# A change to a kernel

A Trainium2 kernel in Tile. Each change is traced through the code before it is run; then its result is given, and at the end why.

## The inputs

From the reference program:

~~~python
D_MODEL = 1024
BATCH = 1
SEQ = 512
DEPTH = 1
N_META = 16
EPS = 1e-6
ATT_HEADS = 8
ATT_HEAD_DIM = 64
ATT_WIDTH = ATT_HEADS * ATT_HEAD_DIM
Q_BLOCK = 128
HGRN_HEADS = 8
HGRN_K = 128
HGRN_V = 128
HGRN_KEY_WIDTH = HGRN_HEADS * HGRN_K
HGRN_WIDTH = HGRN_HEADS * HGRN_V
HGRN_CHUNK = 64
N_GROUPS = 4
EXPERTS_PER_GROUP = 8
N_EXPERTS = N_GROUPS * EXPERTS_PER_GROUP
TOP_K = 2
EXPERT_FF = 512
MOE_BLOCK = 128
IN_SIZES = (ATT_WIDTH, ATT_WIDTH, ATT_WIDTH, ATT_HEADS, HGRN_KEY_WIDTH, HGRN_KEY_WIDTH, HGRN_WIDTH, HGRN_WIDTH, D_MODEL, D_MODEL)
IN_WIDTH = sum(IN_SIZES)
D_FF = 2816
FOURIER_GROUPS = 8
FOURIER_GROUP_DIM = 64
D_FOURIER = FOURIER_GROUPS * FOURIER_GROUP_DIM
D_SCONV = 512
SCONV_WIDTH = 3
DN_HEADS = 4
DN_HEAD_DIM = 128
D_DN = DN_HEADS * DN_HEAD_DIM
DN_CONV_WIDTH = 3
CHUNK = 64
N_BRANCH = 3
PROJ_SIZES = (D_FOURIER, 3 * D_SCONV, 3 * D_DN, D_DN, 2 * DN_HEADS, 2 * DN_HEADS, N_BRANCH * D_MODEL)
_drawn_inputs = setup_inputs
def setup_inputs(seed=0):
    out = dict(first_inputs(seed))
    for name, value in second_inputs(seed + 1).items():
        if name != "x":
            out[name + "_2"] = value
    return out
def setup_inputs(seed=0):
    import zlib
    import numpy as np
    out = dict(_drawn_inputs(seed))
    spreads = {}
    factors = {'hgrn_norm_w': 3.416, 'b_router_group': 6.093, 'b_router_expert': 4.662, 'dn_norm_2': 3.91}
    for name, (base, spread) in spreads.items():
        noise = np.random.default_rng([zlib.crc32(name.encode()), seed]).standard_normal(out[name].shape)
        drawn = base * np.exp(spread * noise) if base else spread * noise
        out[name] = jnp.asarray(drawn.astype(out[name].dtype))
    for name, factor in factors.items():
        out[name] = (out[name] * factor).astype(out[name].dtype)
    return out
~~~

## The kernel

This version passes the check below. Parts that the changes do not touch are left out, as marked.

~~~python
import numpy as np
from contextlib import ExitStack
from collections import deque
from itertools import chain
import concourse.bass as bass
import concourse.tile as tile
from concourse import mybir
F32 = mybir.dt.float32
F32R = mybir.dt.float32r
I32 = mybir.dt.int32
U8 = mybir.dt.uint8
BF = mybir.dt.bfloat16
AF = mybir.ActivationFunctionType
OP = mybir.AluOpType
AX = mybir.AxisListType
PSUM = bass.MemoryType.PSUM
P = 128
D = 1024
KT = D // P
NM = 16
S = 512
NT = S // P
T = NM + S
HT = T // 2
# ... lines 25 to 27 left out
NE = 32
# ... lines 29 to 49 left out
def fourier_tables():
    n = np.arange(HT)[None, :]
    tok = np.zeros((P, 2, 5, HT))
    for r in range(2):
        t = 2 * np.arange(HT)[:, None] + r
        a = 2.0 * np.pi * ((t * n) % T) / T
        for j, f in enumerate((np.cos(a), -np.sin(a))):
# ... lines 57 to 61 left out
    ch = np.zeros((P, 2, P))
    for j, f in enumerate((np.cos(a), np.sin(a))):
        for g in (0, 64):
            ch[g : g + 64, j, g : g + 64] = f / np.sqrt(T * 64.0)
    return tok.astype(np.float32), ch.astype(np.float32)
def shape_constants():
# ... lines 68 to 70 left out
    f = {
        "ident": (p == c),
        "ones": np.ones((P, P)),
# ... lines 74 to 91 left out
    for d in (f, fm, fd):
        off, cols, n = {}, [], 0
        for k, v in d.items():
            v = np.asarray(v, np.float32)
            off[k] = (n, v.shape[1])
            cols.append(v)
            n += v.shape[1]
        arrays.append(np.ascontiguousarray(np.concatenate(cols, 1)))
        offs.append(off)
    return arrays, offs
class Builder:
# ... lines 103 to 108 stand in the diff
        if kw.get("space") is not bass.MemoryType.DRAM:
            kw.setdefault("reuse_waits", "tile")
        return (es or self.es).enter_context(self.tc.tile_pool(name=name, bufs=bufs, **kw))
    def nm(self, s):
        self.uid += 1
        return f"{s}_{self.uid}"
    def t(self, pool, shape, dt=F32, tag=None, name=None):
        n = name or tag
        return pool.tile(list(shape), dt, tag=tag or name, name=self.nm(n))
    def dump(self, name, ap, view=None):
        if name in self.dbg:
            dst = self.dbg[name]
            self.nc.sync.dma_start(view(dst) if view else dst, ap)
# ... lines 122 to 124 left out
        self.C = {}
# ... lines 126 to 152 left out
    def constants(self, pool, j):
        src = self.io[f"consts{j}"]
        ct = self.t(pool, tuple(src.shape), name=f"consts{j}")
        self.nc.sync.dma_start(ct, src)
        for k, (a, w) in self.io["const_off"][j].items():
            self.C[k] = ct[:, a : a + w]
    def banks(self, g, x, s):
# ... lines 160 to 162 left out
        self.ps = self.pool("psum", 1, self.pes, space=PSUM)
    def ptile(self, tag, shape):
        return self.ps.tile(shape, F32, tag=tag, name=self.nm(tag), bufs=self.nb[tag])
# ... lines 166 to 169 left out
    def p1(self):
        return self.ptile("s", [P, 512])
    def ln_exp_table(self, after):
        nc = self.nc
        with self.tc.issue_after(after.ins):
# ... lines 175 to 184 left out
    def after(self, i, j):
        self.tc.add_manual_dep(
            i.ins, j.ins.name, mybir.DependencyInfo(mybir.DependencyClass.NoSync, mybir.DependencyReason.DATA), reason="table")
    def act(self, *args, **kw):
        i = self.nc.scalar.activation(*args, **kw)
        self.after(i, self.table)
        self.last_table_use = i
        return i
# ... lines 193 to 195 left out
    def slab(self, src, r0, kt, c0, ncol, pool=None, share=False):
        nc = self.nc
        wp = pool or self.wp
        def v(x):
            return x[:, : kt * ncol].rearrange("p (k c) -> p k c", k=kt)
        raw = v(wp.tile([P, self.WF], F32, tag="raw", name=self.nm("raw"), bufs=2 if pool else self.raws))
        hi = v(self.t(wp, (P, self.WF), F32R, tag="whi"))
        lo = v(self.t(wp, (P, self.WF), F32R, tag="wlo"))
        nc.sync.dma_start(raw, src[r0 : r0 + kt * P, c0 : c0 + ncol].rearrange("(k p) c -> p k c", p=P))
        self.parts = [], []
        step = max(1, 1024 // ncol)
        for a in range(0, kt, step):
            b = min(kt, a + step)
            self.parts[0].append(nc.scalar.copy(hi[:, a:b], raw[:, a:b]))
            lo_engine = nc.gpsimd if share and (a or share == 2) else nc.vector
            self.parts[1].append(lo_engine.tensor_tensor(lo[:, a:b], raw[:, a:b], hi[:, a:b].bitcast(F32), OP.subtract))
        return hi, lo
    def mm3(self, outs, w, kt, c0, m, x, slices):
        self.run(self.mm3_steps(outs, w, kt, c0, m, x, slices))
    @staticmethod
    def run(steps):
        for _ in steps:
            pass
    def mm3_steps(self, outs, w, kt, c0, m, x, slices, step=2):
# ... lines 220 to 222 left out
        if self.late_low and self.late_low.pop(0):
            for n, (ww, xx) in enumerate(((wh, xh), (wh, xl), (wl, xh))):
                for k in range(kt):
                    for o, (a, b) in zip(outs, slices):
                        nc.tensor.matmul(o, ww[:, k, c0 : c0 + m], xx[:, k, a:b], start=k == 0 and n == 0, stop=k == kt - 1 and n == 2)
            return
        for k in range(kt):
            if k and k % step == 0:
# ... lines 231 to 237 stand in the diff
    def split(self, hi, lo, src):
        return self.nc.scalar.copy(hi, src), self.nc.vector.tensor_tensor(lo, src, hi.bitcast(F32), OP.subtract)
    def gemm(self, src, r0, kt, c0, ncols, x, full, evac, slabw=256, big=False):
        slabw = min(slabw, self.WF // kt)
        for s0 in range(0, ncols, slabw):
            wd = min(slabw, ncols - s0)
            w = self.slab(src, r0, kt, c0 + s0, wd)
            for m in range(0, wd, P):
                self.tile_mm(w, kt, m, x, full, lambda ap: evac((s0 + m) // P, ap), big)
    def slabs(self, src, r0, kt, c0, ncols):
        wd = min(ncols, self.WF // kt // P * P)
        nxt = self.slab(src, r0, kt, c0, wd)
        for s0 in range(0, ncols, wd):
            w = nxt
            for m in range(0, wd, P):
                if m + P == wd and s0 + wd < ncols:
                    nxt = self.slab(src, r0, kt, c0 + s0 + wd, wd)
                yield w, m, (s0 + m) // P
    def tile_mm(self, w, kt, m, x, full, evac, big=False):
        self.run(self.tile_steps(w, kt, m, x, full, evac, big))
    def tile_steps(self, w, kt, m, x, full, evac, big=False):
        if full:
            p = self.pg()
            yield from self.mm3_steps([p[:, 0, :HT], p[:, 1, :HT]], w, kt, m, P, x, [(0, HT), (HT, T)])
            evac(p[:, :, :HT])
        else:
            p = self.pg()[:, 0] if big else self.p1()
            n = x[0].shape[-1]
            yield from self.mm3_steps([p[:, :]], w, kt, m, P, x, [(n - S, n)])
            evac(p[:, :])
# ... lines 268 to 271 left out
    def block1(self, mix_es, h2es):
        nc, tc, io = self.nc, self.tc, self.io
        with ExitStack() as es:
# ... lines 275 to 282 left out
            with ExitStack() as e2:
                tp = self.pool("b1n", 2, e2)
                xt = tp.tile([P, KT, T], F32, tag="xt", name="xt", bufs=1)
                def load(j):
                    (a, b), = self.cols(T, j)
# ... lines 288 to 291 left out
                tiles = self.slabs(io["w_in"], 0, KT, 2568, 1024)
                tiles = chain([next(tiles)], tiles)
# ... lines 294 to 298 left out
            with ExitStack() as e2:
                self.mixers(e2, es, tiles)
# ... lines 301 to 305 left out
    def norm_split(self, tp, h, wcol, x, half):
        nc = self.nc
        (a, b), = self.cols(T, half)
        t = lambda tag: self.t(tp, (P, b - a), tag=tag)
        ss = t("ss")
        nc.scalar.activation(ss, h[:, 0, a:b], AF.Square)
        for k in range(1, KT):
            sq = t("sq")
            nc.scalar.activation(sq, h[:, k, a:b], AF.Square)
# ... lines 315 to 317 left out
        nc.tensor.matmul(p, self.C["ones"], ss, start=True, stop=False)
        nc.tensor.matmul(p, self.C["ones"], sq, start=False, stop=True)
        r = t("r")
        self.act(r, p, AF.Ln, scale=1.0 / D, bias=self.eps)
        self.act(r, r, AF.Exp, scale=-0.5)
# ... lines 323 to 327 left out
    def interleave(a, b, ratio):
        end = object()
        acc = 0.0
        while next(a, end) is not end:
# ... lines 332 to 336 left out
    def mixers(self, es, oes, tiles):
        nc, io, u = self.nc, self.io, self.u
# ... lines 339 to 345 left out
        two_ = [(next(tiles), self.pg()) for _ in range(2)]
        for j, cs in enumerate(self.cols(T)):
# ... lines 348 to 351 left out
        for w, c, m in tiles:
# ... lines 353 to 356 left out
        self.filled, self.hg, self.at, self.late = set(), {}, {}, None
# ... lines 358 to 360 left out
        some = lambda n: [self.gate_item(*g) for _, g in zip(range(n), gates)]
# ... lines 362 to 370 left out
        def hgrn():
            for j in range(4):
                need(("h", j))
                yield from self.hgrn_pair(hw, 2 * j, *self.hg[j])
                self.heads = 2 * j + 2
        def att():
            for j in range(4):
                while ("a", j) not in self.filled:
                    yield
                yield from self.att_pair(self.aw, j, *self.at[j])
# ... lines 381 to 384 left out
        while cores:
            for c in list(cores):
                if next(c, end) is end:
# ... lines 388 to 401 left out
    def filler(self, items):
        items = list(items)
        def load():
            for i, (f, src, key, ok) in enumerate(items):
                if ok():
                    items.pop(i)
                    return f, key, self.slab(*src)
        nxt = load()
        while nxt:
            f, key, w = nxt
            nxt = load()
            yield from f(w)
# ... lines 414 to 418 left out
    def gate_item(self, n, m):
        nc = self.nc
        def ev(p):
# ... lines 422 to 426 left out
            self.act(e, e, AF.Exp, scale=-1.0)
            self.act(e, e, AF.Ln, bias=1.0)
            nc.gpsimd.tensor_tensor(x, x, e, OP.subtract)
            def end():
                i = self.act(x, x, AF.Exp)
# ... lines 432 to 434 left out
        return lambda w: self.tile_steps(w, KT, 0, self.u, False, ev, True), self.w_tile((4616, 5640, 6664)[n] + m * P), ("g", n, m), lambda: True
    def flush(self, after=None):
        end, self.late = self.late, None
        if end:
            i = end()
            if after:
                self.after(i, after)
    def att_items(self, j):
# ... lines 443 to 445 left out
        def tile(shape, tag, full, ev):
            def f(w):
                x = self.t(self.aw, shape, tag=tag)
                st.append(x)
                return self.tile_steps(w, KT, 0, self.u, full, lambda p: ev(x, p), not full)
            return f
        return [
            (tile((P, S), "qa", False, lambda x, p: nc.scalar.mul(x, p, 0.125)), self.w_tile(j * P), None, ok),
            (tile((P, T), "ka", True, lambda x, p: nc.scalar.copy(self.two(x), p)), self.w_tile(512 + j * P), None, ok),
            (tile((P, 5, P), "va", True, lambda x, p: self.to_token_major(self.hq, p, x, 0)), self.w_tile(1024 + j * P), ("a", j), ok),
        ]
    def hgrn_items(self, hq, j):
# ... lines 458 to 460 left out
        for kind, c0 in ((0, 1544), (1, 3592)):
            for m in (0, 1):
                def f(w, kind=kind, m=m):
# ... lines 464 to 466 left out
                    if kind == 0:
                        ev = lambda p: nc.scalar.mul(x[:, m], p, float(np.float32(128 ** -0.5)))
                    else:
                        ev = lambda p: self.to_token_major(hq, p, x, m)
                    return self.tile_steps(w, KT, 0, self.u, kind == 1, ev, kind == 0)
                items.append((f, self.w_tile(c0 + 256 * j + m * P), ("h", j) if kind and m else None, lambda: self.heads >= 2 * j - 2))
        return items
    def att_setup(self, ap_, es):
        nc, io, C, V = self.nc, self.io, self.C, self.V
# ... lines 476 to 479 left out
        with ExitStack() as e2:
            fp = self.pool("attf", 1, e2)
            z = yield from self.few_rows(fp, io["w_in"][:, 1536:1544], 8, self.u)
# ... lines 483 to 485 left out
            self.act(az, az, AF.Exp, scale=-1.0)
            self.act(az, az, AF.Ln, bias=1.0)
            nc.vector.scalar_tensor_tensor(z, z, 0.0, az, OP.min, OP.subtract)
# ... lines 489 to 511 left out
    def att_out(self, xp):
# ... lines 513 to 520 left out
        for w, c, m in self.slabs(self.io["w_attn_out"], 0, 4, 0, D):
# ... lines 522 to 524 left out
            def ev(p):
# ... lines 526 to 544 left out
        nc, C, cd, ct = self.nc, self.C, self.cd, self.ct
# ... lines 546 to 617 left out
        nc, C, V = self.nc, self.C, self.V
# ... lines 619 to 725 left out
            nc.tensor.matmul(pn[:, :], C["ones"], sq, start=True, stop=True)
# ... lines 727 to 730 left out
    def block1_out(self, es):
        nc, io = self.nc, self.io
# ... lines 733 to 735 left out
        for w, c, m in self.slabs(io["w_hgrn_out"], 0, KT, 0, D):
# ... lines 737 to 740 left out
            def ev(p):
# ... lines 742 to 744 left out
            if m == KT - 1:
                first = self.slab(io["w_o"], 0, 1, 0, D)
# ... lines 747 to 750 left out
        raw = self.t(self.mr, (P, 2, D), tag="raw")
# ... lines 752 to 754 left out
        hi = self.mw.tile([P, D], F32R, tag="whi", name=self.nm("whi"), bufs=HL)
# ... lines 756 to 764 left out
        return self.t(pool, (P, 2, D), tag="raw")
# ... lines 766 to 785 left out
    def proj_residual(self, first):
        nc, io, h2 = self.nc, self.io, self.h2
# ... lines 788 to 792 left out
        def slab(k):
            if not k:
                return [a[:, 0] for a in first]
            if not raws:
                raws.extend(self.raw_slabs(io["w_o"][k * P : min(k + 2, KT) * P]))
            return self.split_slab(raws.pop(0))
# ... lines 799 to 822 left out
    def pow_rstd(self, dst, ss, scale=1.0 / D):
# ... lines 824 to 838 left out
    def route(self, rp):
        nc, io, C, V = self.nc, self.io, self.C, self.V
# ... lines 841 to 858 left out
        T, Lg, Lt, ca, cb, sq, fac, hi, lo, cl, st = ([] for _ in range(11))
# ... lines 860 to 902 left out
        add = self.adds
# ... lines 904 to 944 left out
        last = tt(keyg, key0.rearrange("p a b -> p (a b)").unsqueeze(1).to_broadcast([P, 8, 2 * NT]),
# ... lines 946 to 966 left out
        for n, src in enumerate((key0, gates)):
# ... lines 968 to 987 left out
        nc, C = self.nc, self.C
# ... lines 989 to 1018 left out
    def experts(self, es, early, routing):
        nc, io, C = self.nc, self.io, self.C
        self.mr3 = self.pool("moer3", RAWS3, es, side="right")
        xp = self.pool("ex", 2, es, side="right")
        self.nraw, self.held, self.wants, self.pe = 0, {}, deque(), None
# ... lines 1024 to 1076 left out
        for pr in range(NE // 2):
            last = pr == NE // 2 - 1
            ph = self.pg()
            def first(a, b):
# ... lines 1081 to 1100 left out
            with self.in_order():
                first(KT - 2, KT)
            if pr % 2:
                sx = sxn if not last else None
# ... lines 1105 to 1114 left out
            nc.scalar.activation(hs, hv[0], AF.Silu)
            nc.vector.tensor_tensor(hs, hs, hv[1], OP.mult)
            with self.in_order():
                for _ in range(3):
# ... lines 1119 to 1135 left out
        for _ in range(2 * NT):
            with self.in_order():
                next(units)
    def overflow(self):
        nc, tc, io, C = self.nc, self.tc, self.io, self.C
        tt, ts, stt = nc.vector.tensor_tensor, nc.vector.tensor_scalar, nc.vector.scalar_tensor_tensor
        count = nc.values_load(self.maxcount[0:1, 0:1], min_val=0, max_val=S)
        a, b, w, y = (x[:, r] for x in [self.raw_tile() for _ in range(2)] for r in range(2))
# ... lines 1144 to 1149 left out
        with tc.If(count > CAP):
# ... lines 1151 to 1156 left out
            with tc.For_i(CAP, count, CAP):
# ... lines 1158 to 1162 left out
                with tc.For_i(0, NE, 1) as e:
                    ts(kb, kr, base, None, OP.subtract)
# ... lines 1165 to 1185 left out
                    nc.scalar.activation(hu, ph[:ROWS, 0], AF.Silu)
# ... lines 1187 to 1206 left out
    def enter(self, xt, tp, rs, split):
# ... lines 1208 to 1210 left out
        add = self.adds
        act, dve = [], []
        def squares(x, n, i):
            return nc.scalar.activation(tp.tile([P, D], BF, tag="sq", name=self.nm("sq"), bufs=1), x, AF.Square, accum_out=col(ss, n, i))
# ... lines 1215 to 1244 left out
    def meta2(self):
# ... lines 1246 to 1253 left out
        for k in range(KT):
            nc.tensor.matmul(p[:, :NM], self.C["ones"], x[:, k], start=k == 0, stop=k == KT - 1)
# ... lines 1256 to 1261 left out
    def to_features(self, src, i, put):
        pt = self.pg()
        for k in range(KT):
            self.nc.tensor.transpose(pt[:, k // 4, (k % 4) * P : (k % 4 + 1) * P], src[:, k * P : (k + 1) * P], self.C["ident"])
        return [put(4 * a, pt[:, a].rearrange("p (k t) -> p k t", k=4)) for a in range(2)]
    def enter_steps(self, h, x, xt, rs):
        nc = self.nc
        c = lambda i: slice(NM + i * P, NM + (i + 1) * P)
        for i in range(NT):
            parts = self.to_features(self.h2[:, i], i, lambda k, p: self.split(x[0][:, k : k + 4, c(i)], x[1][:, k : k + 4, c(i)], p))
            if i < 2:
                for e in range(2):
                    self.entry[e].extend(p[e] for p in parts)
            if i:
                yield
        for i in range(NT):
            nc.scalar.mul(xt[:, i], xt[:, i], rs[:, 0, i : i + 1])
            self.to_features(xt[:, i], i, lambda k, p: nc.scalar.copy(h[:, k : k + 4, c(i)], p))
# ... lines 1280 to 1319 left out
    def block2(self):
        nc, V, io = self.nc, self.V, self.io
# ... lines 1322 to 1324 left out
        with ExitStack() as es:
# ... lines 1326 to 1328 left out
            self.u2 = x
# ... lines 1330 to 1335 left out
            with ExitStack() as e2:
# ... lines 1337 to 1339 left out
                next(enter)
                nc.sync.dma_start(h[:, :, :NM], io["m2T"].rearrange("(k p) t -> p k t", p=P))
                for e, p in enumerate(self.split(x[0][:, :, :NM], x[1][:, :, :NM], self.meta)):
                    self.entry[e].append(p)
                pre = self.enter_steps(h, x, xt, rs)
                next(pre)
                self.run(enter)
            hp = self.pool("ffh", 1, fes)
# ... lines 1348 to 1354 stand in the diff
            self.weave(gemm, [(3, step(ch[0])), (9, uf(0)), (14, step(ch[0])), (15, uf(1))])
            fes.close()
            def leave():
                self.dump("hb1", h, fm)
                res.close()
                hes.close()
                ses.close()
                self.release_h2()
                self.h = self.merged = self.t(self.pool("b2r", 1, es, side="right"), (P, KT, S), name="hres")
            gemm, acc = self.mixer2(res, ses, ch[1], first, leave)
            xp = self.pool("b2z", 1, es)
            x3 = (self.t(xp, (P, KT, S), F32R, name="x3h"), self.t(xp, (P, KT, S), F32R, name="x3l"))
# ... lines 1367 to 1374 stand in the diff
            self.weave(gemm, [(3, step(ch[0]))])
            self.run(ch[1])
            ses.close()
            res.close()
    def cols(self, n, half=None):
        if half is not None:
            return [(half * n // 2, (half + 1) * n // 2)]
        return [(0, HT), (HT, T)] if n == T else [(0, S)]
    def prod(self, w, kt, m, x, n, half, evac):
        cs = self.cols(n, half)
        if len(cs) == 2:
            p = self.pg()
            o = [p[:, 0, :HT], p[:, 1, :HT]]
            v = p[:, :, :HT]
            view = self.two
        else:
            (a, b), = cs
            v = (self.p1() if half is not None else self.pg()[:, 0])[:, : b - a]
            o = [v]
# ... lines 1394 to 1399 stand in the diff
        n = 0
        for _ in steps:
            n += 1
            while calls and calls[0][0] <= n:
                calls.pop(0)[1]()
        for _, f in calls:
            f()
    def norm_pool(self, es):
        self.np = self.pool("nrm", 2, es, side="right")
        self.sumsq, self.lastsq = [None, None], [None, None]
    def square_sum(self, y, n, k, half):
        nc = self.nc
        for j in range(2) if half is None else (half,):
            (a, b), = self.cols(n, j)
            if k == 0:
                self.sumsq[j] = self.t(self.np, (P, b - a), tag="s")
                nc.scalar.activation(self.sumsq[j], y[:, a:b], AF.Square)
            else:
                sq = self.t(self.np, (P, b - a), tag="q" if k < KT - 1 else "l")
                nc.scalar.activation(sq, y[:, a:b], AF.Square)
                if k < KT - 1:
                    nc.gpsimd.tensor_tensor(self.sumsq[j], self.sumsq[j], sq, OP.add)
                else:
                    self.lastsq[j] = sq
    def norm_chain(self, h, ys, n, half, gout, gin, x, then):
        nc = self.nc
# ... lines 1426 to 1470 stand in the diff
            self.first.append(self.slab(wi, 0, KT, c, 256))
            parts.append(self.parts)
        self.first_split = parts
    def ffn(self, es, n, x, H, acc, wi, wo, pre):
        nc = self.nc
        tp = self.pool("fft", 2, es)
        def finish(i, sa, su, view, half):
            a, b = self.cols(n, half)[0][0], self.cols(n, half)[-1][1]
            nc.vector.tensor_tensor(view(sa), view(sa), su, OP.mult)
            self.split(H[0][:, i, a:b], H[1][:, i, a:b], sa[:, a:b])
        def unit(i, w, half=None, ahead=None):
            if half is None:
                for m in (0, 1):
                    sa = self.t(tp, (P, n), tag="sa")
                    def ev(p, view):
                        self.last_fn = nc.scalar.activation(view(sa), p, AF.Silu)
                    yield from self.prod(w[1], KT, m * P, x, n, half, ev)
                    if m and ahead:
                        ahead()
# ... lines 1490 to 1507 stand in the diff
        for part, nf in enumerate(parts):
            end = part == len(parts) - 1
            gate = None
            for s0 in range(0, nf, 2):
                c0 = (f0 + s0) * P
                nxt = []
                if part or s0:
                    gate = gate or self.slab(wi, 0, KT, c0, 256)
                    w = (self.slab(wi, 0, KT, self.FF + c0, 256), gate)
                    ahead = lambda: nxt.append(self.slab(wi, 0, KT, c0 + 256, 256) if s0 + 2 < nf else self.slab(wo, f0 * P, nf, 0, 256))
                    self.run(unit(s0, w, ahead=ahead))
# ... lines 1519 to 1521 left out
            def tile(w, k, half=None):
                def ev(p, view):
                    a = acc[:, k]
                    if part == 0:
                        nc.scalar.copy(view(a), p)
                    else:
                        nc.vector.tensor_tensor(view(a), view(a), p, OP.add)
                    if end:
                        self.square_sum(a, n, k, half)
                return self.prod(w, nf, k % 2 * P, H, n, half, ev)
            ws = []
            nxt = gate
            for k in range(0, KT, 2):
# ... lines 1535 to 1539 left out
                if k + 2 < KT:
                    nxt = self.slab(wo, f0 * P, nf, (k + 2) * P, 256)
# ... lines 1542 to 1546 left out
        def rest():
            for w, k in ws:
                yield from tile(w, k, 1)
        return rest()
    def mixer2(self, res, ses, pre, first, leave):
        nc, io = self.nc, self.io
        fm = lambda d: d.rearrange("(k p) t -> p k t", p=P)
        m = [a[:, :, :S] for a in self.u2]
        with ExitStack() as es:
            y = self.delta_net(es, pre, first, leave)
# ... lines 1557 to 1565 left out
            def tile(w, k, half=None):
                def ev(p, view):
                    nc.scalar.copy(view(acc[:, k]), p)
                    self.square_sum(acc[:, k], S, k, half)
                return self.prod(w, KT, k % 2 * P, m, S, half, ev)
            ws = []
            for j in range(4):
                w = self.slab(io["w_out_2"], 0, KT, 256 * j, 256)
# ... lines 1574 to 1581 left out
        def rest():
            for w, k in ws:
                yield from tile(w, k, 1)
        return rest(), acc
    def last_branch(self, es, y, out):
        nc, io = self.nc, self.io
        tp = self.pool("brd", KT, es)
        ths = [self.t(tp, (P, S), tag="th") for _ in range(KT)]
        def tanh(m, p):
            self.last_fn = nc.scalar.activation(ths[m], p, AF.Tanh, scale=0.5)
        for w, c, m in self.slabs(io["w_in_2"], 0, KT, 4112 + 2 * D, D):
            self.tile_mm(w, KT, c, self.u2, False, lambda p: tanh(m, p), True)
        for w, c, m in self.slabs(io["w_dn_out_2"], 0, 4, 0, D):
            def ev(p):
# ... lines 1596 to 1599 left out
                nc.vector.scalar_tensor_tensor(out[1][:, m], t, 0.5, out[0][:, m].bitcast(F32), OP.mult, OP.subtract)
            self.tile_mm(w, 4, c, y, False, ev, True)
    def branch(self, es, name, kt, x, src, gate, first):
        nc, io = self.nc, self.io
        tp = self.pool("br" + name, 2, es)
        def tanh(j, p):
            self.last_fn = nc.scalar.activation(ths[j], p, AF.Tanh, scale=0.5)
        for s0 in range(0, D, 256):
            ths = {}
            for w, m, j in self.slabs(io["w_in_2"], 0, KT, 4112 + gate * D + s0, 256):
                ths[j] = self.t(tp, (P, S), tag="th")
                yield from self.tile_steps(w, KT, m, self.u2, False, lambda p: tanh(j, p), True)
            for w, m, j in self.slabs(io[src], 0, kt, s0, 256):
                d = self.merged[:, s0 // P + j]
                def ev(p):
                    if first:
                        nc.vector.scalar_tensor_tensor(d, ths[j], 1.0, p, OP.add, OP.mult)
                    else:
                        nc.vector.scalar_tensor_tensor(ths[j], ths[j], 1.0, p, OP.add, OP.mult)
                        nc.vector.tensor_tensor(d, d, ths[j], OP.add)
                yield from self.tile_steps(w, kt, m, x, False, ev, True)
    def fourier(self, pre, first, leave):
        nc, io, C = self.nc, self.io, self.C
        with ExitStack() as es:
            uf = self.t(self.pool("fou", 1, es), (P, 4, 2, HT), name="uf")
            def tile(j, half):
# ... lines 1626 to 1638 stand in the diff
            tp = self.pool("fot", 2, es)
            yf = (self.t(xp, (P, 4, S), F32R, name="yfh"), self.t(xp, (P, 4, S), F32R, name="yfl"))
            fch = self.t(xp, (P, 256), name="fch")
            nc.sync.dma_start(fch, io["fch"].rearrange("p a b -> p (a b)"))
            ft = self.t(xp, (P, 2, 5, HT), name="ft")
            nc.sync.dma_start(ft, io["ftok"])
            fh = self.t(xp, (P, 2, 5, HT), F32R, name="fth")
            fl = self.t(xp, (P, 2, 5, HT), F32R, name="ftl")
# ... lines 1647 to 1649 left out
            def channels(j):
# ... lines 1651 to 1653 left out
                for r in range(2):
                    p = self.p1()
                    for t in range(2):
                        nc.tensor.matmul(p[:, 256 * t : 256 * t + 256], uf[:, j, r, P * t : P * t + P], fch, start=True, stop=True)
                    for c in range(2):
                        nc.tensor.matmul(q[32 * c : 32 * c + 32, P * r : P * r + P], uf[:, j, r, HT - 32 :], fch[:, P * c : P * c + P], start=True, stop=True)
# ... lines 1660 to 1663 left out
            def tokens(j, ah, al):
                p = self.pg()
                for r in range(2):
                    for i in range(5):
                        n = P if i < 4 else 64
                        for l, w in ((ah, fh), (al, fh), (ah, fl)):
                            nc.tensor.matmul(p[:, r, :HT], l[:n, r, i], w[:n, r, i], start=i == 0 and l is ah and w is fh, stop=i == 4 and w is fl)
                    yield
                e = self.t(tp, (P, HT), tag="fe")
                nc.scalar.copy(e, p[:, 0, :HT])
                y = self.t(tp, (P, S), tag="fy")
                nc.vector.tensor_tensor(y[:, : HT - NM], e[:, NM:], p[:, 1, NM:HT], OP.add)
                nc.vector.tensor_tensor(y[:, HT - NM :], e, p[:, 1, :HT], OP.subtract)
                self.split(yf[0][:, j], yf[1][:, j], y)
            last = None
            for j in range(4):
                a = channels(j)
                yield
                if last:
                    yield from tokens(j - 1, *last)
                last = a
            yield from tokens(3, *last)
            self.dump("yf", yf[0].bitcast(F32), lambda d: d.rearrange("(k p) t -> p k t", p=P))
            yield from self.branch(es, "f", 4, yf, "w_fourier_2", 0, True)
# ... lines 1688 to 1692 left out
    def sconv(self):
        nc, io, V = self.nc, self.io, self.V
        two = self.two
        with ExitStack() as es:
            xp = self.pool("sc", 1, es)
            y = (self.t(xp, (P, 4, S), F32R, name="ysh"), self.t(xp, (P, 4, S), F32R, name="ysl"))
            with ExitStack() as e2:
                tp = self.pool("sct", 1, e2)
                for s0 in range(0, 512, 256):
                    cs = {}
                    for n, off in (("c", 1024), ("h", 1536), ("b", 512)):
                        for w, mo, m in self.slabs(io["w_in_2"], 0, KT, off + s0, 256):
                            j = s0 // P + m
                            if n == "c":
# ... lines 1707 to 1709 left out
                                yield from self.tile_steps(w, KT, mo, self.u2, True, lambda p: nc.scalar.copy(two(c[:, 1 : T + 1]), p))
                                cs[m] = c
                            elif n == "h":
                                ci = two(cs[m][:, 1 : T + 1])
                                yield from self.tile_steps(w, KT, mo, self.u2, True, lambda p: nc.vector.tensor_tensor(ci, ci, p, OP.mult))
                            else:
                                o = self.t(tp, (P, S), tag="co")
                                self.conv(o, cs[m], [V["sconv"][:, 4 * t + j : 4 * t + j + 1] for t in range(3)], NM, S)
                                yield from self.tile_steps(w, KT, mo, self.u2, False, lambda p: nc.vector.tensor_tensor(o, o, p, OP.mult), True)
                                self.split(y[0][:, j], y[1][:, j], o)
            self.dump("ysc", y[0].bitcast(F32), lambda d: d.rearrange("(k p) t -> p k t", p=P))
            yield from self.branch(es, "s", 4, y, "w_sconv_out_2", 1, False)
    def few_rows(self, pool, w, n, x):
        nc, C = self.nc, self.C
# ... lines 1724 to 1730 left out
        for k in range(KT):
            for i in range(2):
                for j, (a, b) in enumerate(self.cols(T)):
# ... lines 1734 to 1736 left out
        nc.scalar.copy(self.two(f), pf[: 2 * n, :, :HT])
# ... lines 1738 to 1747 left out
    def dn_scalars(self, kp, dp):
        nc, io, C, R = self.nc, self.io, self.C, self.R2
        with ExitStack() as e2:
            fp = self.pool("dnf", 1, e2, side="right")
            tk = yield from self.few_rows(fp, io["w_in_2"][:, 4096:4112], 16, self.u2)
# ... lines 1753 to 1760 left out
            self.act(az, az, AF.Exp, scale=-1.0)
            self.act(az, az, AF.Ln, bias=1.0)
            ea = self.t(fp, (P, 8), name="ea")
            self.act(ea, R["alog"], AF.Exp)
# ... lines 1765 to 1777 left out
            nc.tensor.matmul(pt2[:, 8:40], C["ones"], g[:, 1:], start=True, stop=True)
            nc.tensor.matmul(pt2[:, :8], C["ones"][:NM], g[:NM, 0], start=True, stop=True)
# ... lines 1780 to 1788 left out
            self.act(egc, gc, AF.Exp)
            nc.vector.tensor_scalar(egc, egc, -1.0, None, OP.mult)
            etot = self.t(kp, (P, 5, 8), name="etot")
            self.act(etot, tot, AF.Exp)
            ekd = self.t(kp, (P, 5, 8), name="ekd")
            nc.vector.tensor_tensor(ekd, tot, gc, OP.subtract)
            self.act(ekd, ekd, AF.Exp)
# ... lines 1796 to 1809 left out
    def delta_net(self, es, pre, first, leave):
        nc, io, C, V = self.nc, self.io, self.C, self.V
        two = self.two
        H = 4
# ... lines 1814 to 1822 left out
        f = self.fourier(pre, first, leave)
# ... lines 1824 to 1832 left out
        kt = self.t(kp, (P, 5, H * P), name="dkt")
        vt = self.t(kp, (P, 5, H * P), name="dvt")
        self.dnx = (q, k, kt, vt, oacc)
# ... lines 1836 to 1839 left out
        def sums(part, j):
            sq = self.t(tp, (P, T), tag="cv")
            nc.scalar.activation(sq, qk[part][:, j], AF.Square)
            def f():
                for a, b in self.cols(T):
                    pn = self.p1()
                    nc.tensor.matmul(pn[:, :HT], C["ones"], sq[:, a:b], start=True, stop=True)
                    nc.scalar.copy(rsum[:, j, a:b], pn[:, :HT])
            return f
        def l2(part, j):
# ... lines 1850 to 1852 left out
            self.act(r, r, AF.Exp, scale=-0.5)
            nc.vector.scalar_tensor_tensor(x, x, sc, r, OP.mult, OP.mult)
        def features():
            pend, last = [], None
            for part in (2, 1, 0):
                for w, mo, j in self.slabs(io["w_in_2"], 0, KT, 2048 + part * 512, 512):
# ... lines 1859 to 1861 left out
                    self.tile_mm(w, KT, mo, self.u2, True, lambda p: nc.scalar.copy(two(x[:, 1 : T + 1]), p))
# ... lines 1863 to 1865 left out
                    if part == 0:
                        if j == 0:
                            self.ln_exp_table(last)
                            for jj in range(H):
                                l2(1, jj)
                        pend.append(lambda j=j: self.dn_transpose(k[:, j], kt, j))
                    dst = qk[part][:, j] if part < 2 else self.t(tp, (P, T), tag="cv")
                    self.conv(dst, x, [V["dnconv"][:, 12 * t + 4 * part + j : 12 * t + 4 * part + j + 1] for t in range(3)], 0, T)
                    last = nc.scalar.activation(dst, dst, AF.Silu)
# ... lines 1875 to 1881 left out
            self.ln_exp_table(last)
# ... lines 1883 to 1885 left out
        def core(e2):
            yield from features()
            fes.close()
            yield from self.dn_core(e2)
# ... lines 1890 to 1897 left out
        with ExitStack() as e2:
# ... lines 1899 to 1909 left out
                    nc.tensor.matmul(pn[:, :], C["ones"], sqs[j], start=True, stop=True)
# ... lines 1911 to 1913 left out
            def ev(m, p):
# ... lines 1915 to 1924 left out
        nc, C = self.nc, self.C
# ... lines 1926 to 1931 left out
    def dn_core(self, es):
# ... lines 1933 to 1940 left out
        for i in range(NT):
            last = i == NT - 1
# ... lines 1943 to 1946 left out
    def dn_inverse(self, U, n, d):
        nc, C, w_ = self.nc, self.C, self.dw
        H = 4
# ... lines 1950 to 2008 left out
        py = v1(self.p1())
# ... lines 2010 to 2014 left out
    def dn_batch(self, c, d, last=False):
        nc, C, tc = self.nc, self.C, self.tc
        tt, stt = nc.vector.tensor_tensor, nc.vector.scalar_tensor_tensor
        q, k, kt, vt, oacc = self.dnx
        w_ = self.dw
        H = 4
# ... lines 2021 to 2140 left out
def build(nc, tc, io, dbg=None, stop=99):
# ... lines 2142 to 2158 left out
    arrays, io = {}, {"const_off": off}
# ... lines 2160 to 2162 left out
        io[name] = nc.dram_tensor(f"in_{name}_dram", a.shape, mybir.dt.from_np(a.dtype), kind="ExternalInput").ap()
# ... lines 2164 to 2168 left out
~~~

## The check

Each version is built for the chip and then run in the instruction-level simulator with its race detector on. The run must end, and the outputs must be finite and agree with the reference within bounds. A version can fail by a data race, a semaphore race, a deadlock, NaN or inf, wrong values, a read of memory that it has not written, or a refusal by the build. The simulator fills memory that was never written with NaN and refuses most reads of bytes that still belong to an earlier tile. Tile gives a tile its slot at its first write; tiles of one tag take their slots in the order in which the code first writes them, while other ready work may be reordered; a deadlock over slots is found when the kernel is built.

## Change 1, to the kernel above

~~~diff
--- before.py
+++ after.py
@@ -103,6 +103,7 @@
     def __init__(self, nc, tc, io, es, dbg=None):
         self.nc, self.tc, self.io, self.es, self.dbg = nc, tc, io, es, dbg or {}
         self.uid = 0
+        self.marks = {}
         self.last_act = None
         self.late_low = []
     def pool(self, name, bufs, es=None, **kw):
@@ -231,7 +232,7 @@
                 yield
             for n, (ww, xx) in enumerate(((wh, xh), (wh, xl), (wl, xh))):
                 for o, (a, b) in zip(outs, slices):
-                    nc.tensor.matmul(
+                    self.marks[k] = nc.tensor.matmul(
                         o, ww[:, k, c0 : c0 + m], xx[:, k, a:b],
                         start=(k == 0 and n == 0), stop=(k == kt - 1 and n == 2),
                     )
@@ -1348,7 +1349,7 @@
             H = (self.t(hp, (P, 8, T), F32R, name="Hh"), self.t(hp, (P, 8, T), F32R, name="Hl"))
             gemm = self.ffn(fes, T, x, H, acc, io["ffn1_wi_2"], io["ffn1_wo_2"], pre)
             first = []
-            uf = lambda j: lambda: first.append(self.slab(io["w_in_2"], 0, KT, 256 * j, 256, share=True))
+            uf = lambda j: lambda: first.append(self.next_slab(io["w_in_2"], 256 * j, j))
             spill = lambda half, a, b: nc.sync.dma_start(fm(self.hd)[:, :, max(a - NM, 0) : b - NM], h[:, :, max(a, NM) : b])
             ch = [self.norm_chain(h, acc, T, j, gh[:, 8:16], g(2), x, spill) for j in range(2)]
             step = lambda c: lambda: next(c, None)
@@ -1367,8 +1368,8 @@
             h = self.h
             ch = [self.norm_chain(h, acc, S, j, g(3), g(4), x3, None) for j in range(2)]
             self.first = []
-            fw = lambda c: lambda: self.first.append(self.slab(io["ffn2_wi_2"], 0, KT, c, 256, share=True))
-            self.weave(gemm, [(3, step(ch[0])), (9, fw(self.FF)), (14, step(ch[0])), (15, fw(0))])
+            fw = lambda j: lambda: self.first.append(self.next_slab(io["ffn2_wi_2"], (self.FF, 0)[j], j))
+            self.weave(gemm, [(3, step(ch[0])), (9, fw(0)), (14, step(ch[0])), (15, fw(1))])
             gemm = self.ffn(es, S, x3, [a[:, :, :S] for a in x], acc, io["ffn2_wi_2"], io["ffn2_wo_2"], ch[1])
             self.dump("hb2", h, fm)
             ch = [self.norm_chain(h, acc, S, j, gh[:, 40:48], None, None, None) for j in range(2)]
@@ -1394,6 +1395,18 @@
             view = lambda y: y[:, a:b]
         yield from self.mm3_steps(o, w, kt, m, P, x, cs)
         evac(v, view)
+        yield
+    def prods(self, w, kt, ms, x, n, half, evacs):
+        (a, b), = self.cols(n, half)
+        ps = [self.p1()[:, : b - a] for _ in ms]
+        for k in range(kt):
+            if k and k % 2 == 0:
+                yield
+            for m, p in zip(ms, ps):
+                for e, (ww, xx) in enumerate(((w[0], x[0]), (w[0], x[1]), (w[1], x[0]))):
+                    self.marks[k] = self.nc.tensor.matmul(p, ww[:, k, m : m + P], xx[:, k, a:b], start=k == 0 and e == 0, stop=k == kt - 1 and e == 2)
+        for p, evac in zip(ps, evacs):
+            evac(p, lambda y: y[:, a:b])
         yield
     @staticmethod
     def weave(steps, calls):
@@ -1426,45 +1439,57 @@
         (a, b), = self.cols(n, half)
         w = b - a
         t = lambda tag: self.np.tile([P, w], F32, tag=tag, name=self.nm(tag), bufs=1 if len(tag) > 1 else 2)
-        def rstd(parts):
-            p = self.p1()
-            for i, q in enumerate(parts):
-                nc.tensor.matmul(p[:, :w], self.C["ones"], q, start=i == 0, stop=i == len(parts) - 1)
+        def total(p, parts, first, last):
+            i = [nc.tensor.matmul(p[:, :w], self.C["ones"], q, start=first and q is parts[0], stop=last and q is parts[-1]) for q in parts]
+            return i[0]
+        def rstd(p):
             r = t("r")
             self.act(r, p[:, :w], AF.Ln, scale=1.0 / D, bias=self.eps)
-            self.act(r, r, AF.Exp, scale=-0.5)
+            self.rstd_end = self.act(r, r, AF.Exp, scale=-0.5)
             return r
         s = self.sumsq[half]
-        r = rstd([s, self.lastsq[half]])
-        parts = [s]
+        p = self.p1()
+        total(p, [s, self.lastsq[half]], True, True)
+        r = rstd(p)
+        parts = []
         for k in range(KT):
             y = t("y")
             hk = h[:, k, a:b]
             nc.vector.scalar_tensor_tensor(y, ys[:, k, a:b], gout[:, k : k + 1], r, OP.mult, OP.mult)
-            nc.vector.tensor_tensor(hk, hk, y, OP.add)
+            self.sums_end = nc.vector.tensor_tensor(hk, hk, y, OP.add)
             if x is None:
                 nc.sync.dma_start(self.io["outT"][k * P : (k + 1) * P, a:b], hk)
-            elif k == 0:
-                nc.scalar.activation(s, hk, AF.Square)
             else:
-                q = t("q" if k < KT // 2 else f"q{k}")
+                q = t(f"q{k}") if k else s
                 nc.scalar.activation(q, hk, AF.Square)
-                if k < KT // 2:
-                    nc.gpsimd.tensor_tensor(s, s, q, OP.add)
-                else:
-                    parts.append(q)
+                parts.append(q)
         if then:
             then(half, a, b)
         if x is None:
             return
         yield
-        r = rstd(parts)
+        p = self.p1()
+        self.groups = [total(p, parts[i:j], i == 0, j == KT) for i, j in ((0, 3), (3, 6), (6, KT))]
+        r = rstd(p)
         for k in range(KT):
             y = t("y")
             nc.vector.scalar_tensor_tensor(y, h[:, k, a:b], gin[:, k : k + 1], r, OP.mult, OP.mult)
-            nc.scalar.copy(x[0][:, k, a:b], y)
-            (nc.gpsimd if k % 2 else nc.vector).tensor_tensor(x[1][:, k, a:b], y, x[0][:, k, a:b].bitcast(F32), OP.subtract)
+            c = nc.scalar.copy(x[0][:, k, a:b], y)
+            i = nc.vector.tensor_tensor(x[1][:, k, a:b], y, x[0][:, k, a:b].bitcast(F32), OP.subtract)
+            if k == KT - 3:
+                self.copies_end, self.parts_end = c, i
     FF = 2816
+    def among(self, *ks):
+        for i, k in zip(self.groups, ks):
+            self.after(i, self.marks[k])
+    def next_slab(self, src, c, j):
+        w = self.slab(src, 0, KT, c, 256)
+        for x in self.parts[1]:
+            self.after(x, self.parts_end if j else self.sums_end)
+        for x in self.parts[0]:
+            if j:
+                self.after(x, self.copies_end)
+        return w
     def ffn_first(self, wi):
         self.first, parts = [], []
         for c in (self.FF, 0):
@@ -1490,18 +1515,25 @@
                     yield from self.prod(w[0], KT, m * P, x, n, half, lambda p, view: finish(i + m, sa, p, view, half))
             else:
                 su = [self.t(tp, (P, n), tag="su") for _ in range(2)]
-                for m in (0, 1):
-                    yield from self.prod(w[0], KT, m * P, x, n, half, lambda p, view: nc.scalar.copy(view(su[m]), p))
+                if n == S:
+                    yield from self.prods(w[0], KT, (0, P), x, n, half, [lambda p, view, m=m: nc.scalar.copy(view(su[m]), p) for m in (0, 1)])
+                else:
+                    for m in (0, 1):
+                        yield from self.prod(w[0], KT, m * P, x, n, half, lambda p, view: nc.scalar.copy(view(su[m]), p))
                 for m in (0, 1):
                     sa = self.t(tp, (P, n), tag="sa")
                     def ev(p, view):
-                        nc.scalar.activation(view(sa), p, AF.Silu)
+                        fn = nc.scalar.activation(view(sa), p, AF.Silu)
+                        if n == S and half == 0:
+                            self.after(fn, self.copies_end)
                         finish(i + m, sa, view(su[m]), view, half)
                     yield from self.prod(w[1], KT, m * P, x, n, half, ev)
         step = lambda: next(pre, None)
         step()
         self.late_low = [True, False, True] if n == T else []
-        self.weave(unit(0, self.first, 0), [(6 if n == T else 12, step)])
+        self.weave(unit(0, self.first, 0), [(4 if n == S else 6 if n == T else 12, step)])
+        if n == S:
+            self.among(1, 3, 5)
         self.weave(unit(0, self.first, 1), [(4 * i, step) for i in range(1, 5)])
         f0 = 0
         parts = (8, 6, 8)
@@ -1626,13 +1658,14 @@
                 (a, b), = self.cols(T, half)
                 def ev(p, view):
                     nc.scalar.copy(uf[:, j, :, a // 2 : b // 2].rearrange("p r t -> p t r"), p.rearrange("p (t r) -> p t r", r=2))
-                return self.prod(first[j // 2], KT, j % 2 * P, self.u2, T, half, ev)
+                return ev
             def tiles(half):
-                for j in range(4):
-                    yield from tile(j, half)
+                for j in (0, 2):
+                    yield from self.prods(first[j // 2], KT, (0, P), self.u2, T, half, [tile(j, half), tile(j + 1, half)])
             step = lambda: next(pre, None)
             step()
-            self.weave(tiles(0), [(8, step)])
+            self.weave(tiles(0), [(4, step)])
+            self.among(4, 5, 6)
             self.run(tiles(1))
             leave()
             xp = self.pool("fo", 1, es)
~~~

### Trace

1. The hunks in order.
- `__init__`: adds the dict `self.marks`.
- `mm3_steps`: stores the last matmul of each k in `self.marks[k]`; operands unchanged.
- `block2`, first site: `uf(j)` calls `next_slab` (tags raw, whi, wlo); `share=True` is gone, so the `lo` subtracts run on VectorE.
- `block2`, second site: `fw(j)` likewise, columns `(self.FF, 0)[j]`.
- New `prods`: two PSUM tiles of tag "s" accumulate side by side.
- `norm_chain`: `total` and `rstd` split; squares kept in `s`, q1..q7; three matmul groups in one "s" tile; handles `sums_end`, `copies_end`, `parts_end`, `groups`; `lo` all on VectorE.
- New `among`, `next_slab`: NoSync order edges.
- `ffn`: `prods` for n == S, Silu after `copies_end`, step at 4, `among(1, 3, 5)`.
- `fourier`: `tile` returns `ev`, `prods` per slab, step at 4, `among(4, 5, 6)`.

2. Column arguments. `fw(0)` gives `self.FF` = 2816 and `fw(1)` gives 0, the old order. In `fourier`, old `j % 2 * P` of `first[j // 2]` becomes `(0, P)` of `first[0]` with `tile(0), tile(1)` and of `first[1]` with `tile(2), tile(3)`. `uf[:, j]` receives the same columns.

3. `prods` arithmetic. Widths are 256 (S) or 264 (T), inside one 512-value bank. Each tile has `start=k == 0 and e == 0` and `stop=k == kt - 1 and e == 2`. Can the second `start` clear the bits of the first group? The Trainium skill, PSUM — Partial Sum Buffer, states that a first matmul clears the bits of its own bank only; `p1` tiles are `[P, 512]` fp32, 2 KiB, a whole bank each, so the groups are independent. `m=m` binds each evacuation to its `su[m]`. Yields fall before k = 2, 4, 6 and after the evacuations: 4 per call.

4. `total` flags. First call: start on `s`, stop on `lastsq`. Groups (0,3), (3,6), (6,8): start needs `i == 0` and `q is parts[0]`, so only `s`; stop needs `j == KT` and the last part, q7. All eight squares are summed once, equal to the old GpSimd sum plus q4..q7. `s` is overwritten at k = 0 after the first `total` read it, as a tracked write after read.

5. Tags q1..q7 have `bufs=1`. Chain 1 writes q1 only after chain 0's groups read it. First site: `ch[0]` steps at weave counts 3 and 14, so its groups are traced before `fourier` first steps `ch[1]`. Same for the second site. In ffn1 `pre` is `enter_steps`, and the last `ch` has `x is None` and returns before any q tile. Growth is 3 × 264 × 4 = 3168 bytes per partition; the pool total cannot be formed from the printed lines.

6. PSUM "s" slots in `fourier`. `step()` runs chain 1 phase one: tile S0, written by `total`, freed after Ln. `prods` j=0 takes A, B. At count 4, after both evacuations, `step` takes C (groups), then `prods` j=2 takes D, E. `among` is called after the weave, so `marks[4..6]` are the last matmuls of k = 4, 5, 6 into E, from j=2. Group 0 is the first write of C and now follows `marks[4]`. So D and E are first written before C, although the code writes C first.

7. Does that close a cycle over slots? Tiles of one tag are first written in code order: C, then D, then E. D's first matmul (k = 0) therefore comes after C's first write. C's first write is `groups[0]`, which is `i[0]` of `total(p, parts[0:3], True, False)`, the matmul with start. The direction of `after`: in `act`, `self.after(i, self.table)` places the activation after the table load, so `self.after(i, self.marks[k])` places group 0 after `marks[4]`. `marks[4]` accumulates into E, after E's k = 0 matmul with start, which follows C's first write. The chain reads: group 0 → first write of D, E → `marks[4]` → group 0.

8. Check of which `marks` entries are current. `self.weave(tiles(0), [(4, step)])` runs both `prods` calls to the end before `self.among(4, 5, 6)`. `prods` j=2 overwrites `marks[0..7]`. Count by hand: yields 1, 2, 3 before k = 2, 4, 6 of j=0, yield 4 after `evac`; `calls[0][0] <= n` holds at n = 4, so `step` runs before `ps = [self.p1()...]` of j=2. `self.groups` at that time belongs to chain 1, since chain 0 set it at count 14 and chain 1 resets it now. The order C before D, E in code stands, and the edge points the other way. The count of "s" slots is set in lines left out; the cycle of step 7 rests on first-write order and does not need it. With three free slots and D, E allowed ahead, the cycle would vanish, but that contradicts the stated order for one tag.

9. The ffn2 site. `unit(0, self.first, 0)` with n == S: `prods` A, B, yield 4, `step` takes C, then `prod(w[1], ...)` for m = 0 and m = 1, each a `p1` tile because `half is not None`, four yields each. `mm3_steps` records `marks`; `late_low` is empty for S. `among(1, 3, 5)` binds to m = 1's tile E. Group 0 follows a matmul into E at k = 1, while C precedes D and E in code: the same cycle. `self.after(fn, self.copies_end)` also puts D's Silu after chain 1's copy at k = 5, which needs `r`, hence C. With D, E and C all live this needs three slots, and with two it locks whatever the order.

10. `next_slab` edges. At count 9, `sums_end` is chain 0's add at k = 7, set at count 3. At count 15, `parts_end` and `copies_end` are set by the step at 14, whose phase two runs to the generator's end. All names exist before use, and each edge points to an earlier traced instruction on the same engine: `lo` subtracts and `sums_end` on VectorE, `hi` copies and `copies_end` on ScalarE. These agree with trace order and add no cycle.

11. Operands. The VectorE subtract `x[1] = y - x[0].bitcast(F32)` has two SBUF inputs from partition 0. Evacuations in `prods` are ScalarE copies from PSUM. The removed GpSimd adds carried only data waits that the groups now take on `q` directly.

12. Weighing. Arithmetic, flags and names hold. The `among` edges make the first write of C wait on matmuls into tiles of tag "s" that the code writes later, at both sites, the `fourier` one met first. Under first-write order per tag this is unsatisfiable on every schedule and should be found at build. The doubt is whether manual edges displace that order given enough slots. The forecast is a deadlock.

Verdict before the run: it deadlocks (chance of passing: 36 in 100).

### Result

The version deadlocked.

~~~text
DeadlockException: Deadlock detected!
Tile whi_1953_13832 (needed by I-13835, InstTensorCopy from kernel.py::210) is waiting for a slot of tag 'whi' of pool 'w1024' (bufs=2); all of that tag's slots are held by whi_1943_13766, whi_1946_13772.
Tile raw_1967_13931 (needed by I-13934, InstDMACopy from kernel.py::205) is waiting for a slot of tag 'raw' of pool 'w1024' (bufs=3); all of that tag's slots are held by raw_1952_13831, raw_1957_13865, raw_1960_13871.
If the tiles on a line above must be live at the same time, raise bufs= for their tag or give some of them another tag.
  line 2198, in kernel: with tile.TileContext(nc) as tc:
~~~

## Trying a fix

Steps 7 and 9 found the cycle. `whi_1943` and `whi_1946` are likely the two `branch` gate slabs: their matmuls read `u2`, whose second half waits for the locked groups. So `whi_1953` and `raw_1967` wait too. The edges can use marks already traced when the groups are.

~~~diff
--- before.py
+++ after.py
@@ -1532,7 +1532,9 @@
         step()
         self.late_low = [True, False, True] if n == T else []
-        self.weave(unit(0, self.first, 0), [(4 if n == S else 6 if n == T else 12, step)])
-        if n == S:
-            self.among(1, 3, 5)
+        def spread():
+            step()
+            if n == S:
+                self.among(1, 3, 5)
+        self.weave(unit(0, self.first, 0), [(4 if n == S else 6 if n == T else 12, spread)])
         self.weave(unit(0, self.first, 1), [(4 * i, step) for i in range(1, 5)])
         f0 = 0
@@ -1665,6 +1667,5 @@
             step = lambda: next(pre, None)
             step()
-            self.weave(tiles(0), [(4, step)])
-            self.among(4, 5, 6)
+            self.weave(tiles(0), [(4, lambda: (step(), self.among(4, 5, 6)))])
             self.run(tiles(1))
             leave()
~~~

At count 4 `marks` holds the matmuls of the finished `prods` call, so every group edge points to an earlier traced matmul and needs no later "s" tile. The Silu edges then also point backward, and two "s" slots would do. Buffers and arithmetic are unchanged. The remaining risk is a second fault that the lock hid, such as the order edges of `next_slab`. A pass is likely. Chance of passing: 82 in 100.

The patched version passed the check.

The pass bears out the cycle: each group's edge now points to a matmul traced before it. The patch cures the fault for the check; it was not run on a chip. It gives up the spread over the later tiles' matmuls: the edges only keep groups from running before marks in the preceding `prods`. The two sites were not tried separately. Reading the held slabs as `branch` gate slabs rests partly on left-out lines.

## Why change 1 failed

The deciding rule comes from the check: tiles of one tag are first written in code order, so no order edge may make a tile's first write wait on a write into a later tile of that tag. Before the change no manual edge ran from the norm's matmuls to those of the woven product. They waited for their data and a slot, both of which earlier instructions could supply.

On a chip. The build stops while the instructions are being ordered, so no program exists and nothing reaches a chip.

The trace in hindsight. Steps 6, 7 and 8 decided the `fourier` site and hold. The doubt of step 12 is settled: the manual edges did not displace tag order. One claim of step 9 is false: with two slots the Silu edge need not lock "whatever the order". With C first written before D and E, C is free after its Ln without waiting for either, so D's Silu can follow. The pass does not settle how many "s" slots there are. The trace did not foresee that the message would name whi and raw rather than "s".

To carry over. When a change orders one stream's matmuls after marked matmuls of a woven generator, count the yields to see which tile of the shared tag the code writes first. No edge may place a tile's first write after a write into a later tile of that tag.
